# A change to a kernel

A Trainium2 kernel in raw Bass. Each change is traced through the code before it is run; then its result is given, and at the end why.

## The inputs

From the reference program:

~~~python
D_MODEL = 1024
BATCH = 1
SEQ = 128
DEPTH = 1
DEC_BATCH = 1
DEC_SEQ = 1024
PAST_LEN = 128
GRID_W = 64
RWKV_HEADS = 8
RWKV_HEAD_DIM = 64
RWKV_WIDTH = RWKV_HEADS * RWKV_HEAD_DIM
DECAY_LORA = 64
ICLR_LORA = 64
GATE_LORA = 128
N_DIRS = 2
FOURIER_GROUPS = 4
FOURIER_GROUP_DIM = 128
FOURIER_WIDTH = FOURIER_GROUPS * FOURIER_GROUP_DIM
N_BRANCHES = 2
D_FF = 2816
N_MOD = 9
NORM_EPS = 1e-6
GN_EPS = 64e-5
OFF_WD = 3 * RWKV_WIDTH
OFF_AD = OFF_WD + N_DIRS * DECAY_LORA
OFF_GD = OFF_AD + N_DIRS * ICLR_LORA
OFF_F = OFF_GD + GATE_LORA
OFF_GATE = OFF_F + FOURIER_WIDTH
PROJ_W = OFF_GATE + N_BRANCHES * D_MODEL
kernel_name = "hybrid_rwkv7_fnet_macaron_diffusion_step"
_drawn_inputs = setup_inputs
def setup_inputs(seed: int = 0) -> dict:
    key = jax.random.key(seed)
    ks = iter(jax.random.split(key, 40))
    nrm = lambda shape, s: jax.random.normal(next(ks), shape, jnp.float32) * s
    L, D = DEPTH, D_MODEL
    st_shape = (DEC_BATCH, DEPTH, RWKV_HEADS, RWKV_HEAD_DIM, RWKV_HEAD_DIM)
    conv = nrm((L, 3, 3 * RWKV_WIDTH), 0.2)
    conv = conv.at[:, 1].add(1.0)
    return {
        "x_prompt": nrm((BATCH, SEQ, D), 1.0),
        "x_sample": nrm((DEC_BATCH, DEC_SEQ, D), 1.0),
        "state_rwkv_fwd": nrm(st_shape, 0.5),
        "state_rwkv_bwd": nrm(st_shape, 0.5),
        "c": nrm((DEC_BATCH, D), 1.0),
        "c_ctx": nrm((D,), 1.0),
        "ada_w": nrm((L, D, N_MOD * D), 0.5 * D ** -0.5),
        "ada_b": nrm((L, N_MOD * D), 0.01),
        "norm_w": 1.0 + nrm((L, 3, D), 0.02),
        "ffn1_w13": nrm((L, D, 2 * D_FF), D ** -0.5),
        "ffn1_w2": nrm((L, D_FF, D), D_FF ** -0.5),
        "ffn2_w13": nrm((L, D, 2 * D_FF), D ** -0.5),
        "ffn2_w2": nrm((L, D_FF, D), D_FF ** -0.5),
        "w_in": nrm((L, D, PROJ_W), D ** -0.5),
        "gate_b": nrm((L, N_BRANCHES, D), 0.1),
        "conv_rkv": conv,
        "w0": nrm((L, N_DIRS, RWKV_WIDTH), 2.0) - 2.0,
        "w_up": nrm((L, N_DIRS, DECAY_LORA, RWKV_WIDTH), 0.5 * DECAY_LORA ** -0.5),
        "a0": nrm((L, N_DIRS, RWKV_WIDTH), 0.5),
        "a_up": nrm((L, N_DIRS, ICLR_LORA, RWKV_WIDTH), 0.5 * ICLR_LORA ** -0.5),
        "g_up": nrm((L, GATE_LORA, RWKV_WIDTH), GATE_LORA ** -0.5),
        "k_k": 0.85 + nrm((L, RWKV_WIDTH), 0.1),
        "k_a": 1.0 + nrm((L, RWKV_WIDTH), 0.1),
        "r_k": nrm((L, RWKV_HEADS, RWKV_HEAD_DIM), 0.1),
        "lnx_w": 1.0 + nrm((L, RWKV_WIDTH), 0.02),
        "lnx_b": nrm((L, RWKV_WIDTH), 0.02),
        "w_o_rwkv": nrm((L, RWKV_WIDTH, D), RWKV_WIDTH ** -0.5),
        "w_fourier": nrm((L, FOURIER_WIDTH, D), FOURIER_WIDTH ** -0.5),
        "w_out": nrm((L, D, D), D ** -0.5),
        "final_norm": 1.0 + nrm((D,), 0.02),
    }
def setup_inputs(seed=0):
    import zlib
    import numpy as np
    out = dict(_drawn_inputs(seed))
    spreads = {}
    factors = {'state_rwkv_fwd': 8.0,
     'state_rwkv_bwd': 8.0,
     'gate_b': 7.455,
     'lnx_w': 8.0,
     'lnx_b': 8.0,
     'final_norm': 2.932}
    for name, (base, spread) in spreads.items():
        noise = np.random.default_rng([zlib.crc32(name.encode()), seed]).standard_normal(out[name].shape)
        drawn = base * np.exp(spread * noise) if base else spread * noise
        out[name] = __import__('jax').numpy.asarray(drawn.astype(out[name].dtype))
    for name, factor in factors.items():
        out[name] = (out[name] * factor).astype(out[name].dtype)
    return out
~~~

## The kernel

This version passes the check below. Parts that the changes do not touch are left out, as marked.

~~~python
from contextlib import ExitStack, contextmanager
import numpy as np
import concourse.bass as bass
from concourse import mybir
ALU = mybir.AluOpType
ACT = mybir.ActivationFunctionType
F32 = mybir.dt.float32
F32R = mybir.dt.float32r
P = 128
D = 1024
KT = D // P
T_CTX = 128
T_LAT = 1024
T = T_CTX + T_LAT
CH = 384
NC = T // CH
F_TILES = 2816 // P
HEADS, HD = 8, 64
W = HEADS * HD
CT = W // P
CK = 64
FG, FD = 4, 128
LORA = 64
NTT = T // P
# ... lines 25 to 28 left out
J_WD, J_AD, J_GD, J_F, J_GATE = 12, 13, 14, 15, 19
J_END = 35
# ... lines 31 to 42 left out
class Kit:
# ... lines 44 to 50 left out
        self.gate = self.resident("gate", [P, 3, KT, 2])
        self.ones = self.resident("ones", [P, P])
        self.eps = self.resident("eps", [P, 2])
# ... lines 54 to 56 left out
    def sem(self, name):
        s = self.nc.alloc_semaphore(name)
        self.stage_sems.append(s)
        return s
# ... lines 61 to 66 left out
    def col(self, name, i=0, n=1):
        a = PACK[name][0]
        return self.vec[:, a + i:a + i + n]
# ... lines 70 to 98 left out
class Roots:
    SQ = 3
    def __init__(self, kit, ctx, tag, prev, banks, n_inv):
        self.kit, self.nc, self.prev, self.banks, self.n_inv = kit, kit.nc, prev, banks, n_inv
        buf = lambda name, shape: ctx.enter_context(kit.nc.sbuf_tensor(f"{name}_{tag}", shape, F32))
# ... lines 104 to 108 left out
    def at(self, buf, k, c):
        return buf[:, k, c * CH:(c + 1) * CH]
# ... lines 111 to 114 left out
    def square(self, eng, owner, c, i):
# ... lines 116 to 136 left out
    def root(self, act, c):
# ... lines 138 to 140 left out
    def reciprocal(self, dve, c):
        inv = self.inv[:, c % self.n_inv]
        dve.wait_ge(self.rms_ready, c + 1)
        self.nc.vector.reciprocal(inv, inv).then_inc(self.inv_ready, 1)
        dve.wait_ge(self.inv_ready, c + 1)
class Following(Roots):
    opens = False
    def __init__(self, kit, ctx, n, h_hi, h_lo, prev, banks):
        super().__init__(kit, ctx, f"n{n}", prev, banks, 2)
        self.n, self.h_hi, self.h_lo = n, h_hi, h_lo
        buf = lambda name, shape: ctx.enter_context(kit.nc.sbuf_tensor(f"{name}_n{n}", shape, F32))
# ... lines 152 to 154 left out
        self.xn_ready, self.hi_ready = kit.sem(f"xn_ready_n{n}"), kit.sem(f"hi_ready_n{n}")
        self.full_ready = [kit.sem(f"full_ready_{o}_n{n}") for o in ("act", "pool")]
        self.h_ready = [kit.sem(f"h_ready_{o}_n{n}") for o in ("pool", "dve")]
    def wait_ready(self, pe, c):
        for odd in range(2):
            pe.wait_ge(self.h_ready[odd], KT // 2 * (c + 1))
    def affine(self, c, k, cond):
        return (self.kit.scale[:, self.n, k, cond:cond + 1], self.kit.mod[:, 3 * self.n, k, cond:cond + 1])
    def full_free(self, eng, m):
        if m >= DEEP:
            eng.wait_ge(self.h_ready[(m - DEEP) % 2], (m - DEEP) // 2 + 1)
    def scaled(self, dve, m):
# ... lines 167 to 170 left out
        self.nc.vector.tensor_tensor(self.xn[m % DEEP], self.at(self.kit.x, k, c), self.inv[:, c % 2], ALU.mult)\
            .then_inc(self.xn_ready, 1)
    def low(self, eng, m):
# ... lines 174 to 180 stand in the diff
        for d in range(4):
            add(1, d)
# ... lines 183 to 186 left out
        self.reciprocal(dve, 0)
        add(1, 6)
        add(1, 7)
        for m in range(3):
            self.scaled(dve, m)
            add(2, m)
        add(2, 3)
        self.scaled(dve, 3)
        self.low(dve, 1)
        self.scaled(dve, 4)
        self.scaled(dve, 5)
        self.low(dve, 3)
        add(2, 4)
        self.scaled(dve, 6)
        add(2, 5)
        self.low(dve, 5)
        self.scaled(dve, 7)
# ... lines 204 to 218 stand in the diff
        act.wait_ge(self.xn_ready, m + 1)
        for cond, a, b in segments(c):
            scale, shift = self.affine(c, k, cond)
# ... lines 222 to 224 left out
        if m % 2 == 0:
            self.full_free(act, m)
            for cond, a, b in segments(c):
                scale, shift = self.affine(c, k, cond)
# ... lines 229 to 231 left out
    def scalar(self, act, first_high):
# ... lines 233 to 251 left out
        for m in range(KT, NC * KT):
            if m == KT + 3:
                act.wait_ge(self.xn_ready, KT)
                self.root(act, 2)
            self.high(act, m)
    def odd_full(self, pool, m):
        c, k = divmod(m, KT)
        pool.wait_ge(self.xn_ready, m + 1)
        self.full_free(pool, m)
        for cond, a, b in segments(c):
            ins = self.nc.gpsimd.tensor_scalar(self.full[m % DEEP][:, a:b], self.xn[m % DEEP][:, a:b],
                                               *self.affine(c, k, cond), ALU.mult, ALU.add)
        ins.then_inc(self.full_ready[1], 1)
    def pool(self, pool):
        for i in range(4):
            self.square(pool, 1, 0, i)
        for i in range(3):
            self.square(pool, 1, 1, i)
# ... lines 270 to 276 stand in the diff
            if m in (3, 5, 6, 7):
                self.square(pool, 1, 2, (3, 5, 6, 7).index(m))
    def tensor(self, pe):
        self.stats(pe, 2)
class Opening:
# ... lines 282 to 288 left out
    def __init__(self, kit, ctx, scratch, tag):
        nc = kit.nc
        self.nc = nc
        with ExitStack() as before:
            self.first = before.enter_context(nc.sbuf_tensor("ada_first", [P, 2, 4, 2, D], F32))
# ... lines 294 to 298 left out
        self.kit, self.n, self.h_hi, self.h_lo = kit, 0, h_hi, h_lo
        buf = lambda name, shape: scratch.enter_context(nc.sbuf_tensor(f"{name}_n0", shape, F32))
# ... lines 301 to 316 left out
        self.S = {q: kit.sem(q) for q in names}
# ... lines 318 to 320 left out
    def at(self, buf, k, c):
        return buf[:, k, c * CH:(c + 1) * CH]
# ... lines 323 to 335 left out
        kit = self.kit
# ... lines 337 to 412 left out
    def scalar(self, act, split_weights):
        nc, kit, S = self.nc, self.kit, self.S
# ... lines 415 to 421 left out
        def root(c):
# ... lines 423 to 444 left out
        nc, kit, S = self.nc, self.kit, self.S
# ... lines 446 to 479 left out
        S = self.S
# ... lines 481 to 502 left out
        nc, kit = self.nc, self.kit
# ... lines 504 to 509 left out
        kit = self.kit
# ... lines 511 to 524 left out
    def vector(self, dve, split_weights):
        nc, kit, S = self.nc, self.kit, self.S
        def low(m):
            c, k = divmod(m, KT)
            dve.wait_ge(self.hi_ready, m + 1)
            dve.wait_ge(self.full_ready, m + 1)
            nc.vector.tensor_tensor(self.at(self.h_lo, k, c), self.full[m % DEEP],
                                    self.at(self.h_hi, k, c).bitcast(F32), ALU.subtract).then_inc(self.h_ready, 1)
# ... lines 533 to 538 left out
        def normed(m):
            c, k = divmod(m, KT)
            if m >= DEEP:
                dve.wait_ge(self.hi_ready, m - DEEP + 1)
                dve.wait_ge(self.full_ready, m - DEEP + 1)
            nc.vector.tensor_tensor(self.xn[m % DEEP], self.at(kit.x, k, c), self.inv[:, c], ALU.mult)\
                .then_inc(self.xn_ready, 1)
# ... lines 546 to 556 left out
def hidden_stage(kit, tag, tiles, ku, w_up, w_down, norm, moving, combine, gate, prev=None, after=None):
# ... lines 558 to 571 left out
    part = Part()
    part.tiles, part.pairs, part.up_done, part.x_added, part.g_ready, part.w_ready = \
        tiles, pairs, up_done, x_added, g_ready, w_ready
    with ExitStack() as ctx:
        buf = lambda name, shape, dt=F32: ctx.enter_context(nc.sbuf_tensor(f"{name}_{tag}", shape, dt))
# ... lines 577 to 652 left out
        def scalar(act):
            def high(q, f, slot, pair, first):
# ... lines 655 to 661 left out
            def step(i, par, c, early, last):
# ... lines 663 to 697 left out
        def low(dve, q, f, slot):
            dve.wait_ge(w_hi_ready[q], f + 1)
            nc.vector.tensor_tensor(wlo[q][:, slot], raw_of(q, slot), whi[q][:, slot].bitcast(F32),
                                    ALU.subtract).then_inc(w_ready[q], 1)
# ... lines 702 to 706 left out
        def vector(dve):
# ... lines 708 to 715 left out
            def step(i, par, c, early, last):
# ... lines 717 to 878 left out
def ffn(kit, tag, n, w13, w2, prev=None):
# ... lines 880 to 890 left out
        self.ident, self.pair_ones = self.squares[:, 0], self.squares[:, 1]
# ... lines 892 to 896 left out
def projection(kit, mix, x_saved, cst, kd_sum, streams, v_back, g_last, prev):
# ... lines 898 to 908 left out
    S = {q: kit.sem("wo_" + q) for q in names}
# ... lines 910 to 912 left out
    ORDER = [J_WD, J_AD] + list(range(8, 12)) + list(range(4, 8)) + list(range(0, 4)) + list(range(J_GD, J_END))
    CONV_AT, V_AT, WT, W_AT = 2, 2, 6, 10
    FOLD = 8
    part = lambda c: slice(c * CH, (c + 1) * CH)
# ... lines 917 to 919 left out
    window = lambda p: divmod(p - W_AT, WT) if W_AT <= p < W_AT + WT * CT else (None, None)
# ... lines 921 to 923 left out
    with ExitStack() as ctx:
        buf = lambda name, shape, dt=F32: ctx.enter_context(nc.sbuf_tensor(name, shape, dt))
# ... lines 926 to 934 left out
        row = buf("row_out", [P, 2, T + 4])
# ... lines 936 to 942 left out
        def sync(sp):
            sp.wait_ge(prev.up_done, prev.tiles * 3)
            for p in range(2):
                sp.dma_start(raw[:, p], kit.dram["w_in"][ORDER[p]]).then_inc(loaded[p], 16)
# ... lines 947 to 951 left out
            def load_keys(kc):
# ... lines 953 to 955 left out
                sp.dma_start(kk[:, kc % 2], mix[CT + kc]).then_inc(kk_in[kc % 2], 16)
            def store_operands(ct, d):
                for q, out in enumerate(outs(d)):
                    sp.wait_ge(S["out_ready"], outs_before(ct, d) + q + 1)
                    sp.dma_start(by_chunk(streams[d, q, ct]), out).then_inc(stored[d], 16)
# ... lines 961 to 963 left out
            for p in range(J_END):
                j, par = ORDER[p], p % 2
# ... lines 966 to 971 stand in the diff
                    sp.dma_start(mix[j][:, T_CTX:T], row[:, par, T_CTX + 3:T + 3]).then_inc(row_stored[par], 16)
                else:
# ... lines 974 to 978 left out
                    if J_F <= j < J_GATE:
                        sp.wait_ge(S["fold_step"], FOLD * (j - J_F + 1))
                    sp.dma_start(mix[j], row[:, par, 0:T]).then_inc(row_stored[par], 16)
# ... lines 982 to 997 left out
                if w == 0:
# ... lines 999 to 1004 left out
                    sp.dma_start(k_row, mix[CT + ct]).then_inc(S["k_in"], 16)
                    if ct + 1 < CT:
                        load_keys(ct + 1)
                if w == 3:
# ... lines 1009 to 1011 left out
                    else:
# ... lines 1013 to 1023 stand in the diff
        def scalar(act):
            def high(p, first=False):
# ... lines 1026 to 1029 left out
            def first_weights():
                high(0, True)
                high(1, True)
# ... lines 1033 to 1064 left out
            def square(kc):
# ... lines 1066 to 1069 left out
            def root(kc, c):
# ... lines 1071 to 1132 left out
        def low(dve, p):
            dve.wait_ge(w_hi_ready, p + 1)
            nc.vector.tensor_tensor(wlo[:, p % 2], raw[:, p % 2], whi[:, p % 2].bitcast(F32), ALU.subtract)\
                .then_inc(w_ready, 1)
# ... lines 1137 to 1140 left out
        def vector(dve):
# ... lines 1142 to 1168 left out
            def divide(kc, chunks=range(NC)):
                for c in chunks:
                    m, v = kc * NC + c + 1, sq[:, part(c)]
                    dve.wait_ge(S["kk_rooted"], m)
                    nc.vector.tensor_scalar(v, v, 1e-12, None, ALU.max).then_inc(S["kk_guarded"], 1)
                    dve.wait_ge(S["kk_guarded"], m)
                    nc.vector.reciprocal(v, v).then_inc(S["kk_inverted"], 1)
                    dve.wait_ge(S["kk_inverted"], m)
                    nc.vector.tensor_tensor(kk[:, kc % 2, part(c)], kk[:, kc % 2, part(c)], v, ALU.mult)\
                        .then_inc(S["kk_ready"], 1)
# ... lines 1179 to 1207 left out
            def fold(p):
                tt, n = nc.vector.tensor_tensor, FOLD * (ORDER[p] - J_F)
                halves = row[:, p % 2, T_CTX:T].rearrange("p (h r c) -> p h r c", h=2, c=GRID // 2)
                left, right = halves[:, 0], halves[:, 1]
                apart, together = edges[:, 0], edges[:, 1]
                dve.wait_ge(evicted, p * 3 + 3)
                if n:
                    dve.wait_ge(S["fold_step"], n)
                tt(apart, halves[:, :, 1:8, 0], halves[:, :, 15:8:-1, 0], ALU.subtract).then_inc(S["fold_step"], 1)
                tt(together, halves[:, :, 1:8, 0], halves[:, :, 15:8:-1, 0], ALU.add).then_inc(S["fold_step"], 1)
                tt(left[:, 0, 1:32], left[:, 0, 1:32], right[:, 0, 31:0:-1], ALU.subtract).then_inc(S["fold_step"], 1)
                tt(left[:, 1:16, 1:32], left[:, 1:16, 1:32], right[:, 15:0:-1, 31:0:-1], ALU.subtract)\
                    .then_inc(S["fold_step"], 1)
                dve.wait_ge(S["fold_step"], n + 3)
                for half, src in ((left, apart), (right, together)):
                    nc.vector.tensor_copy(half.rearrange("p (k r) c -> p k r c", k=2)[:, :, 1:8, 0], src)\
                        .then_inc(S["fold_step"], 1)
                nc.vector.scalar_tensor_tensor(right[:, 0, 1:32], right[:, 0, 1:32], 2.0, left[:, 0, 31:0:-1], ALU.mult,
                                               ALU.add).then_inc(S["fold_step"], 1)
                dve.wait_ge(S["fold_step"], n + 4)
                nc.vector.scalar_tensor_tensor(right[:, 1:16, 1:32], right[:, 1:16, 1:32], 2.0, left[:, 15:0:-1, 31:0:-1],
                                               ALU.mult, ALU.add).then_inc(S["fold_step"], 1)
# ... lines 1230 to 1239 stand in the diff
                    convolve(p)
                if p == W_AT - 1:
                    divide(0)
                ct, w = window(p)
                if w == 0 and ct + 1 < CT:
                    scale(ct + 1)
                if w == 1:
                    add_up(ct, 1)
# ... lines 1248 to 1256 stand in the diff
                    products(ct, 0)
        def gpsimd(pool):
            norm.pool(pool)
            pool.wait_ge(saved, 16 * KT)
            for ct in range(CT):
# ... lines 1262 to 1264 left out
                r = row[:, (V_AT + ct) % 2]
# ... lines 1266 to 1286 left out
        def tensor(pe):
# ... lines 1288 to 1300 left out
            def sums(kc, c):
# ... lines 1302 to 1354 left out
def scans(kit, cst, streams, v_rows, n_blocks, x_blocks, o, g_last, states_in, states_out, prev):
    nc = kit.nc
    NU = 2 * NTT
# ... lines 1358 to 1364 stand in the diff
    bkv_loaded = [kit.sem(f"sc_bkv_loaded{p}") for p in range(BKV)]
    x_out = [kit.sem(f"sc_x_out{p}") for p in range(2)]
    n_in = [kit.sem(f"sc_n_in{p}") for p in range(2)]
    x_in = [kit.sem(f"sc_x_in{p}") for p in range(2)]
# ... lines 1369 to 1372 left out
    with ExitStack() as ctx:
        buf = lambda name, shape, dt=F32: ctx.enter_context(nc.sbuf_tensor("sc_" + name, shape, dt))
        nkr = buf("nkr", [P, NKR, 2, CT, 2, 2, CK])
        n45 = buf("n45", [P, 2, 2, HEADS, CK])
        xy16 = buf("xy16", [P, 2, 2, HEADS, CK])
# ... lines 1378 to 1388 left out
        live = lambda k: 0 <= k < NU
# ... lines 1390 to 1392 left out
        slots = range(-4, NU + 1)
# ... lines 1394 to 1400 left out
        diagonal = lambda v: v.rearrange("p (g r) -> p g r", g=2)[:, :, 0:8 * BL].rearrange(
            "p g (s t) -> p g s t", t=BL)[:, :, :, 0:8]
        matrix = lambda v: v[:, 0:BL * BL].rearrange("p (s t) -> p s t", t=BL)
# ... lines 1404 to 1406 left out
        def blocks_of(k, c, b):
# ... lines 1408 to 1413 stand in the diff
        def load_bkv(sp, k):
# ... lines 1415 to 1421 left out
        def load_unit(sp, k):
            if live(k):
                if k >= AR:
                    sp.wait_ge(S["z_done"], 2 * (k - AR) + 2)
                load_ar(sp, k)
                if k >= BKV:
                    sp.wait_ge(S["full7"], f7(k - BKV, "kb1"))
                load_bkv(sp, k)
# ... lines 1430 to 1441 stand in the diff
                    sp.wait_ge(S["turned_block"], k + 1)
                    sp.dma_start(x_blocks[k].rearrange("w p f -> p w f"), lane_x[:, k % 2, :, 0:BL * BL]).then_inc(x_out[k % 2], 16)
                if m >= 0:
                    load_unit(sp, m + 5)
                k = m + 2
                if live(k):
# ... lines 1448 to 1460 stand in the diff
                    sp.dma_start(states_out[d], z[:, 0, d]).then_inc(S["states_out"], 16)
            sp.wait_ge(S["states_out"], 32)
            prev.rows_out(sp)
        def gpsimd(pool):
# ... lines 1465 to 1470 left out
            nc.gpsimd.memset(xy16[:], 0.0).then_inc(S["preset"], 1)
            nc.gpsimd.memset(n45[:], 0.0).then_inc(S["preset"], 1)
# ... lines 1473 to 1481 stand in the diff
                                        g_last[:, m % 2, :, 2 * (m // 2) + c:2 * (m // 2) + c + 1]
                                        .broadcast_to([P, CT, HD]), ALU.mult).then_inc(S["zg_ready"], 1)
            def blocks_out(k):
                pool.wait_ge(S["am_ready"], 4 * k + 4)
                for c in range(1 if k < 2 else 2):
                    for b in range(4):
                        pool.dma_start(*blocks_of(k, c, b)).then_inc(S["n_out"], 16)
# ... lines 1489 to 1506 stand in the diff
        def scalar(act):
            copy = lambda out, src: nc.scalar.activation(out, src, ACT.Copy)
            def turn_block(k):
                act.wait_ge(S["lane_step"], LANE * (k + 1))
                copy(matrix(lane_x[:, k % 2, 1]).rearrange("p t s -> p s t"), matrix(lane_x[:, k % 2, 0]))\
                    .then_inc(S["turned_block"], 1)
            def from6(n, q, out):
                act.wait_ge(S["full6"], f6(n, q))
                copy(out, bank[6][:]).then_inc(S["free6"], 1)
            def from7(n, q, out):
                act.wait_ge(S["full7"], f7(n, q))
                copy(out, bank[7][:]).then_inc(S["free7"], 1)
            def corrected(m, c):
                act.wait_ge(S["u_done"], 2 * m + c + 1)
                copy(uv[half(c), m % 2, :, 0, c], bank[0][half(c), 0:CT * HD].rearrange("p (c i) -> p c i", c=CT))\
                    .then_inc(S["u_act"], 1)
            def level(k, w):
                act.wait_ge(S["am_ready"], 4 * k + 4)
                if k >= 2:
                    act.wait_ge(S["full6"], f6(k - 2, ("q4", "q5")[w]))
# ... lines 1527 to 1536 left out
            def values(n):
                act.wait_ge(S["full7"], f7(n, "v"))
# ... lines 1539 to 1541 left out
                ins.then_inc(S["free7"], 1)
            def turned_keys(n, c):
                act.wait_ge(S["full7"], f7(n, f"kb{c}"))
                copy(kb[:, n % 2, :, c], bank[7][:].rearrange("p (c i) -> p c i", c=CT)).then_inc(S["free7"], 1)
            for m in slots:
                n = m + 1
# ... lines 1548 to 1554 stand in the diff
                    act.wait_ge(S["preset"], 7)
                if live(m + 2):
                    turn_block(m + 2)
                if live(m):
                    corrected(m, 0)
                if live(n):
# ... lines 1561 to 1566 stand in the diff
                if live(m):
                    corrected(m, 1)
# ... lines 1569 to 1583 left out
        def vector(dve):
            tt = nc.vector.tensor_tensor
            dve.wait_ge(S["masks_in"], 16)
# ... lines 1587 to 1589 left out
            def plus_one(n, q):
                dve.wait_ge(S["full6"], f6(n, q))
                tt(q_plus[:], eights(bank[6][:]), masks[:, M_EYE].rearrange("p (h t) -> p h t", h=1)
                   .broadcast_to([P, HEADS, CK]), ALU.add).then_inc(S["free6"], 1)
# ... lines 1594 to 1597 left out
            def masked(k, r, e):
                dve.wait_ge(S["am_done"], 2 * k + r + 1)
                tt(nkr[:, k % NKR, e, 2 * r:2 * r + 2].rearrange("p x c m t -> p (x c) (m t)"),
                   bank[4 + e][:].rearrange("p (x f) -> p x f", x=4),
                   masks[:, M_WITHIN].rearrange("p (x f) -> p x f", x=1).broadcast_to([P, 4, 2 * CK]),
                   ALU.mult).then_inc(S["am_ready"], 1)
# ... lines 1604 to 1612 left out
            def row(k, s):
                L, base = 7 - s, LANE * k
                N, X = diagonal(lane_n[:, k % 2]), diagonal(lane_x[:, k % 2, 0])
                if s == 6:
                    if k == 0:
                        dve.wait_ge(S["preset"], 7)
                    dve.wait_ge(n_in[k % 2], 16 * (k // 2 + 1))
                    if k >= 2:
                        dve.wait_ge(x_out[k % 2], 16 * (k // 2))
                    nc.vector.tensor_copy(X[:, :, 6, 7:8], N[:, :, 6, 7:8]).then_inc(S["lane_step"], 1)
                    return
                done = base + 2 * (6 - s) - 1
                p = prod[:, 0:2 * L * L].rearrange("p (g t j) -> p g t j", g=2, t=L)
                dve.wait_ge(S["lane_step"], done)
                tt(p, N[:, :, s:s + 1, s + 1:8].broadcast_to([64, 2, L, L]),
                   X[:, :, s + 1:8, s + 1:8].rearrange("p g j t -> p g t j"), ALU.mult).then_inc(S["lane_step"], 1)
                dve.wait_ge(S["lane_step"], done + 1)
                nc.vector.tensor_reduce(X[:, :, s, s + 1:8], p, mybir.AxisListType.X, ALU.add)\
                    .then_inc(S["lane_step"], 1)
            def corner(k, step):
                done = LANE * k + 13 + step
                N, X = matrix(lane_n[:, k % 2]), matrix(lane_x[:, k % 2, 0])
                p = prod[:].rearrange("p (i t j) -> p i t j", i=8, t=8)
                dve.wait_ge(S["lane_step"], done)
                if step == 0:
                    ins = tt(p, N[:, 0:8, 8:16].rearrange("p i (t j) -> p i t j", t=1).broadcast_to([64, 8, 8, 8]),
                             X[:, 8:16, 8:16].rearrange("p (i j) t -> p i t j", i=1).broadcast_to([64, 8, 8, 8]),
                             ALU.mult)
                elif step == 2:
                    ins = tt(p, X[:, 0:8, 0:8].rearrange("p i (t j) -> p i t j", t=1).broadcast_to([64, 8, 8, 8]),
                             half_way[:].rearrange("p (i j) t -> p i t j", i=1).broadcast_to([64, 8, 8, 8]), ALU.mult)
                else:
# ... lines 1645 to 1651 stand in the diff
                if live(k):
                    masked(k, 0, 0)
                if live(m):
                    corrected(m, 0)
                if live(k):
                    masked(k, 0, 1)
# ... lines 1658 to 1686 left out
        def tensor(pe):
# ... lines 1688 to 1790 left out
            for m in slots:
# ... lines 1792 to 1835 left out
                if live(n):
# ... lines 1837 to 1844 left out
                    pe.wait_ge(S["free6"], f6(n, "x64"))
# ... lines 1846 to 1853 left out
                if live(n):
                    if n:
                        pe.wait_ge(S["u_act"], 2 * n)
                        pe.wait_ge(S["u_dve"], 2 * n)
# ... lines 1858 to 1862 left out
    part = Part()
    part.engines(sync, scalar, vector, gpsimd, tensor)
    return part
def head_norm(kit, cst, mix, o, kd_sum, o_hi, o_lo, waves):
    nc = kit.nc
    s = {q: kit.sem("hn_" + q) for q in (
        "loaded", "mean_done", "centered", "rk_ones", "rk_ready", "squared", "var_done", "rooted", "inverted", "scaled",
# ... lines 1870 to 1881 stand in the diff
        bank = lambda m, q: kit.banks[4 * (m % 2) + q][:, 0:CH]
        waves_bank = lambda u: kit.banks[4 * (u % 2) + 3]
        def skewed(stages):
            for t in range(steps + max(lag for lag, _ in stages)):
                for lag, piece in stages:
                    if 0 <= t - lag < steps:
# ... lines 1888 to 1899 stand in the diff
            sp.dma_start(waves.dft[:], kit.dram["dft_latents"]).then_inc(s["dft_in"], 16)
        def tensor(pe):
            def sums(m):
                if m >= 2:
                    pe.wait_ge(s["rooted"], m - 1)
                nc.tensor.matmul(bank(m, 0), cst.pair_ones, at(o, m), start=True, stop=True).then_inc(s["mean_done"], 1)
            def variance(m):
# ... lines 1907 to 1913 stand in the diff
                nc.tensor.matmul(bank(m, 1), rk_ones[:, ct_of(m)], at(kd_sum, m), start=True, stop=True)\
                    .then_inc(s["bonus_done"], 1)
            def gate(m):
                if m >= 2:
                    pe.wait_ge(s["gated"], m - 1)
                elif m == 0:
                    pe.wait_ge(s["loaded"], 32)
                nc.tensor.matmul(bank(m, 2), g_up[:, ct_of(m) * P:(ct_of(m) + 1) * P], gd[:, part(m)],
                                 start=True, stop=True).then_inc(s["gate_done"], 1)
            def channels(u):
# ... lines 1924 to 1933 left out
                for q in range(FG):
# ... lines 1935 to 1937 left out
                    if u > 2:
                        i, odd = (u - 3) % 4, (u - 3) // 4
                        ins = nc.tensor.matmul(out[:, q * FD:(q + 1) * FD],
# ... lines 1941 to 1947 stand in the diff
                act.wait_ge(s["rk_ready"], m + 1)
                nc.scalar.activation(at(r, m), at(o, m), ACT.Square).then_inc(s["squared"], 1)
            def root(m):
                act.wait_ge(s["var_done"], m + 1)
                nc.scalar.activation(at(r, m), bank(m, 0), ACT.Sqrt, scale=1.0 / HD, bias=kit.eps[:, 1:2])\
                    .then_inc(s["rooted"], 1)
            def affine(m):
                act.wait_ge(s["scaled"], m + 1)
                nc.scalar.activation(at(r, m), at(o, m), ACT.Identity, scale=kit.col("lnx_w", ct_of(m)),
                                     bias=kit.col("lnx_b", ct_of(m))).then_inc(s["affine"], 1)
            def high(m):
                act.wait_ge(s["gated"], m + 1)
                nc.scalar.activation(at(o_hi, m), at(o, m), ACT.Copy).then_inc(s["hi_ready"], 1)
            def channels(u):
# ... lines 1962 to 1969 left out
                elif u == 2:
                    ins = nc.scalar.activation(waves.g_left[0:2, :], src[0:2, :], ACT.Copy)
# ... lines 1972 to 1988 stand in the diff
                nc.vector.tensor_tensor(at(v, m), bank(m, 1), at(v, m), ALU.mult).then_inc(s["bonus_v"], 1)
            def gated(m):
# ... lines 1991 to 2004 stand in the diff
                nc.gpsimd.tensor_tensor(at(v, m), at(v, m), at(r, m), ALU.add).then_inc(s["with_bonus"], 1)
            def low(m):
# ... lines 2007 to 2013 stand in the diff
    return part_of
# ... lines 2015 to 2017 left out
        buf = lambda name, shape: before.enter_context(nc.sbuf_tensor(name, shape, F32))
# ... lines 2019 to 2026 left out
def fourier(kit, waves, f_hi, f_lo, x_saved, prev):
# ... lines 2028 to 2031 left out
    with ExitStack() as ctx:
        buf = lambda name, shape, dt=F32: ctx.enter_context(nc.sbuf_tensor(name, shape, dt))
# ... lines 2034 to 2040 left out
        ORDER = [4, 5, 6, 7, 0, 1, 2, 3]
# ... lines 2042 to 2147 left out
    part = Part()
    part.engines(sync, scalar, vector, gpsimd, tensor)
    part.s, part.before = s, prev.s
# ... lines 2151 to 2154 left out
        self.kit, self.nc, self.mix = kit, kit.nc, mix
# ... lines 2156 to 2187 left out
def final_norm(kit, out, prev):
    nc = kit.nc
    scaled, stored = kit.sem("fn_scaled"), kit.sem("fn_stored")
# ... lines 2191 to 2193 left out
        at = norm.at
# ... lines 2195 to 2235 left out
def program(nc, dram, y_out, states_out):
    scratch = lambda name, shape, dt=F32: nc.dram_tensor(name, shape, dt).ap()
    mix, x_saved = scratch("mix", (J_END, P, T)), scratch("x_saved", (KT, P, T))
    streams, v_back = scratch("streams", (2, 4, CT, P, T)), scratch("v_back", (CT, P, T))
    n_blocks = scratch("n_blocks", (2 * NTT, HEADS, 2, 4, 16, 16))
    x_blocks = scratch("x_blocks", (2 * NTT, 2, 64, 256))
    with ExitStack() as ctx:
        kit = Kit(nc, ctx, dram)
        mixer = ExitStack()
        with ExitStack() as decays:
            with kit.stage():
                first = ffn(kit, "ffn1", 0, "ffn1_w13", "ffn1_w2")
                cst = Constants(kit, mixer)
                o, kd_sum = kit.x[:, 0:CT], kit.x[:, CT:KT]
# ... lines 2250 to 2305 left out
def kernel(x_prompt, x_sample, state_rwkv_fwd, state_rwkv_bwd, c, c_ctx, ada_w, ada_b, norm_w, ffn1_w13, ffn1_w2,
# ... lines 2307 to 2315 left out
    pair_ones = np.kron(np.eye(2, dtype=np.float32), np.ones((HD, HD), np.float32))
# ... lines 2317 to 2347 left out
~~~

## The check

Each version is built for the chip and then run in the instruction-level simulator with its race detector on. The run must end, and the outputs must be finite and agree with the reference within bounds. A version can fail by a data race, a semaphore race, a deadlock, NaN or inf, wrong values, a read of memory that it has not written, or a refusal by the build. The simulator fills memory that was never written with NaN and refuses most reads of bytes that still belong to an earlier tile. The race detector takes semaphore waits and drains, with what follows from them, as order. Queue order serves between TensorE's matmuls and transposes, except in the row-tile case below; on another engine it does not order a compute instruction's write after an earlier compute instruction's read, whatever the distance. It also counts as data races, when nothing orders them, two engines on one PSUM bank and 32-partition quadrant, reads included; two matmuls from different row tiles of one tiling mode into one bank and quadrant; and two Pool instructions in which different Q7 cores both read or both write the same 16 partitions, the cores being counted from each operand's start partition. A wait on an engine's compute instruction covers its earlier compute instructions. Most reads of SBUF or PSUM bytes last written under another tensor's name are refused, padding included.

## Change 1, to the kernel above

~~~diff
--- before.py
+++ after.py
@@ -174,7 +174,7 @@
         c, k = divmod(m, KT)
         eng.wait_ge(self.hi_ready, m + 1)
         eng.wait_ge(self.full_ready[m % 2], m // 2 + 1)
-        engine = self.nc.vector if m % 2 else self.nc.gpsimd
+        engine = self.nc.vector if m % 2 or m >= KT else self.nc.gpsimd
         engine.tensor_tensor(self.at(self.h_lo, k, c), self.full[m % DEEP], self.at(self.h_hi, k, c).bitcast(F32),
                              ALU.subtract).then_inc(self.h_ready[m % 2], 1)
     def beside_vector(self, dve, add):
@@ -204,15 +204,19 @@
         add(2, 6)
         add(2, 7)
     def vector(self, dve):
+        self.reciprocal(dve, 1)
         self.low(dve, 7)
+        dve.wait_ge(self.h_ready[0], KT // 2)
         for m in range(KT, NC * KT):
-            if m % KT == 0:
-                if m > KT:
-                    dve.wait_ge(self.xn_ready, KT)
-                self.reciprocal(dve, m // KT)
+            if m == 2 * KT:
+                self.low(dve, m - 2)
+                self.low(dve, m - 1)
+                dve.wait_ge(self.xn_ready, KT)
+                self.reciprocal(dve, 2)
             self.scaled(dve, m)
-            if (m - 2) % 2 and m - 2 > KT - 1:
+            if KT <= m - 2 < 2 * KT - 2 or m - 2 >= 2 * KT:
                 self.low(dve, m - 2)
+        self.low(dve, NC * KT - 2)
         self.low(dve, NC * KT - 1)
     def high(self, act, m):
         c, k = divmod(m, KT)
@@ -270,7 +274,7 @@
         for m in range(NC * KT):
             if m % 2:
                 self.odd_full(pool, m)
-            else:
+            elif m < KT:
                 self.low(pool, m)
             if m == 1:
                 self.square(pool, 1, 1, 3)
@@ -966,6 +970,11 @@
                 if p + 2 < J_END:
                     sp.wait_ge(w_ready, p + 1)
                     sp.dma_start(raw[:, par], kit.dram["w_in"][ORDER[p + 2]]).then_inc(loaded[par], 16)
+                ct, w = window(p)
+                if w == 4:
+                    store_operands(ct, 1)
+                if w == (4 if ct == CT - 1 else 5):
+                    store_operands(ct, 0)
                 if conv_index(p) is not None:
                     sp.wait_ge(conv_done, conv_index(p) + 1)
                     sp.dma_start(mix[j][:, 0:T_CTX], row[:, par, 1:T_CTX + 1]).then_inc(row_stored[par], 16)
@@ -1013,11 +1022,6 @@
                         rows_stored(11)
                         sp.wait_ge(v_stored[1], 32)
                     sp.dma_start(r_row, mix[ct]).then_inc(S["r_in"], 16)
-                ct, w = window(p)
-                if w == 4:
-                    store_operands(ct, 1)
-                if w == (4 if ct == CT - 1 else 5):
-                    store_operands(ct, 0)
         def rows_out(sp):
             for par in range(2):
                 sp.wait_ge(row_stored[par], rows_before(par, J_END))
@@ -1230,10 +1234,10 @@
             for d in range(2):
                 nc.vector.memset(g_pad[:, d, :, 0:1], 1.0).then_inc(S["pads"], 1)
             for p in range(J_END):
+                if p and J_F <= ORDER[p - 1] < J_GATE:
+                    fold(p - 1)
                 if 2 <= p + 1 < J_END:
                     low(dve, p + 1)
-                if p and J_F <= ORDER[p - 1] < J_GATE:
-                    fold(p - 1)
                 if p == W_AT - 2:
                     scale(0)
                 if conv_index(p) is not None:
@@ -1248,9 +1252,9 @@
                 if w == 2:
                     add_up(ct, 0)
                 if w == 3 and ct + 1 < CT:
-                    divide(ct + 1, (0, 1))
+                    divide(ct + 1, (0,))
                 if w == 4 and ct + 1 < CT:
-                    divide(ct + 1, (2,))
+                    divide(ct + 1, (1, 2))
                 if w == 4:
                     products(ct, 1)
                 if w == (4 if ct == CT - 1 else 5):
@@ -1358,7 +1362,7 @@
     AR, BKV, NKR = 6, 5, 5
     BL = 16
     names = ("masks_in", "preset", "states_in", "states_out", "am_done", "am_ready", "n_out", "n45_ready",
-             "n_out_act", "lane_step", "turned_block", "full6", "free6", "full7", "free7", "u_done", "u_act", "u_dve", "z_done",
+             "n_out_act0", "n_out_act1", "lane_step", "turned_block", "full6", "free6", "full7", "free7", "u_done", "u_act", "u_dve", "z_done",
              "z_ready", "zg_ready", "o_done", "o_ready", "a_done", "a_out", "wa_done", "wa_out", "wy_done")
     S = {q: kit.sem("sc_" + q) for q in names}
     ar_loaded = [kit.sem(f"sc_ar_loaded{p}") for p in range(AR)]
@@ -1408,6 +1412,10 @@
             at = 64 * c + BL * b
             return (n_blocks[k, :, c, b].rearrange("h s t -> s h t"),
                     nkr[at:at + BL, k % NKR, :, :, c, 0, BL * b:BL * b + BL].rearrange("s e x t -> s (e x) t"))
+        def inverses_of(k, c, b):
+            at = 64 * c + BL * b
+            return (xy16[at:at + BL, k % 2, :, :, BL * b:BL * b + BL].rearrange("s w h t -> s (w h) t"),
+                    x_blocks[k].rearrange("w (h c b) (s t) -> c b s (w h) t", c=2, b=4, t=BL)[c, b])
         def load_ar(sp, k):
             for q in range(2):
                 sp.dma_start(*ar_of(k, q)).then_inc(ar_loaded[k % AR], 16)
@@ -1430,12 +1438,15 @@
         def first_loads(sp):
             load_unit(sp, 0)
             sp.dma_start(masks[:], kit.dram["masks"]).then_inc(S["masks_in"], 16)
+            load_unit(sp, 1)
+            load_unit(sp, 2)
             for d in range(2):
                 sp.dma_start(z[:, 1, d], states_in[d]).then_inc(S["states_in"], 16)
         prev.follow_loads = first_loads
         def sync(sp):
-            for k in range(1, 5):
-                load_unit(sp, k)
+            sp.wait_ge(n_in[0], 16)
+            load_unit(sp, 3)
+            load_unit(sp, 4)
             for m in slots:
                 k = m + 2
                 if live(k):
@@ -1448,13 +1459,9 @@
                     sp.wait_ge(x_out[k % 2], 16 * (k // 2 + 1))
                     if k >= 2:
                         sp.wait_ge(S["full7"], f7(k - 2, "y32"))
-                    for c in range(2):
+                    for c in range(2 if k else 1):
                         for b in range(4):
-                            at = 64 * c + BL * b
-                            sp.dma_start(xy16[at:at + BL, k % 2, :, :, BL * b:BL * b + BL]
-                                         .rearrange("s w h t -> s (w h) t"),
-                                         x_blocks[k].rearrange("w (h c b) (s t) -> c b s (w h) t", c=2, b=4, t=BL)[c, b]
-                                         ).then_inc(x_in[k % 2], 16)
+                            sp.dma_start(*inverses_of(k, c, b)).then_inc(x_in[k % 2], 16)
                 if m in (1, 2):
                     d = m - 1
                     sp.wait_ge(S["z_ready"], 2 * d + 2)
@@ -1473,9 +1480,9 @@
             pool.wait_ge(S["preset"], 5)
             for p in range(2):
                 nc.gpsimd.memset(lane_x[:, p, 0, 0:BL * (BL + 1):BL + 1], 1.0).then_inc(S["preset"], 1)
-            pool.wait_ge(S["masks_in"], 16)
-            pool.wait_ge(S["states_in"], 32)
             def grown(m, c):
+                if m == 0 and c == 0:
+                    pool.wait_ge(S["states_in"], 32)
                 if m or c:
                     pool.wait_ge(S["z_ready"], 2 * m + (1 if c else -1))
                 nc.gpsimd.tensor_tensor(zg[:, c], z_of(m),
@@ -1489,18 +1496,17 @@
             def lanes_in(k):
                 pool.wait_ge(S["n_out"], 64 * (k + 1) if k < 2 else 128 * k)
                 if k < 2:
-                    pool.wait_ge(S["n_out_act"], 64 * (k + 1))
+                    pool.wait_ge(S[f"n_out_act{k}"], 64)
                 if k >= 2:
                     pool.wait_ge(S["lane_step"], LANE * (k - 1))
                 pool.dma_start(lane_n[:, k % 2, 0:BL * BL], n_blocks[k].rearrange("h c b s t -> (h c b) (s t)"))\
                     .then_inc(n_in[k % 2], 16)
-            grown(0, 0)
             for m in slots:
                 if live(m):
                     grown(m, 1)
                 if live(m + 4):
                     blocks_out(m + 4)
-                if 0 < m + 1 < NU:
+                if live(m + 1):
                     grown(m + 1, 0)
                 if live(m + 4):
                     lanes_in(m + 4)
@@ -1548,7 +1554,7 @@
                 if m + 4 < 2:
                     act.wait_ge(S["am_ready"], 4 * (m + 4) + 4)
                     for b in range(4):
-                        act.dma_start(*blocks_of(m + 4, 1, b)).then_inc(S["n_out_act"], 16)
+                        act.dma_start(*blocks_of(m + 4, 1, b)).then_inc(S[f"n_out_act{m + 4}"], 16)
                 if live(m - 1) and first_visit(m - 1):
                     outputs(m - 1)
                 if m + 2 == 0:
@@ -1561,6 +1567,10 @@
                     from7(n, "y", y[:].rearrange("p h t -> p (h t)"))
                 if live(m + 2):
                     level(m + 2, 0)
+                if m + 2 == 0:
+                    act.wait_ge(x_out[0], 16)
+                    for b in range(4):
+                        act.dma_start(*inverses_of(0, 1, b)).then_inc(x_in[0], 16)
                 if live(n):
                     from6(n, "x32", x_wide[:].rearrange("p h t -> p (h t)"))
                     from7(n, "y32", y_wide[:].rearrange("p h t -> p (h t)"))
@@ -1645,7 +1655,17 @@
                     ins = nc.vector.tensor_reduce(half_way[:] if step == 1 else X[:, 0:8, 8:16], p,
                                                   mybir.AxisListType.X, ALU.add)
                 ins.then_inc(S["lane_step"], 1)
-            for m in slots:
+            def lanes(l):
+                for s in range(6, -1, -1):
+                    row(l, s)
+                for step in range(4):
+                    corner(l, step)
+            for k in range(3):
+                for r, e in ((0, 0), (0, 1), (1, 0), (1, 1)):
+                    masked(k, r, e)
+            lanes(0)
+            lanes(1)
+            for m in slots[3:]:
                 n, l, k = m + 1, m + 3, m + 4
                 if live(m - 1) and not first_visit(m - 1):
                     outputs(m - 1)
@@ -1870,12 +1890,14 @@
         "affine", "bonus_done", "bonus_v", "with_bonus", "gate_done", "gated", "hi_ready", "lo_ready",
         "f_in", "dft_in", "g_done", "g_ready")}
     r_loaded, v_loaded = ([kit.sem(f"hn_{q}_loaded{ct}") for ct in range(CT)] for q in "rv")
+    r_first = [kit.sem(f"hn_r_first{c}") for c in range(NC)]
     with ExitStack() as ctx:
         buf = lambda name, shape, dt=F32: ctx.enter_context(nc.sbuf_tensor(name, shape, dt))
         r, v = buf("hn_r", [P, CT, T]), buf("hn_v", [P, CT, T])
         gd, g_up = buf("hn_gd", [P, T]), buf("hn_g_up", [P, W])
         rk_ones = buf("hn_rk_ones", [P, CT, P])
         f, cs = buf("fo_f", [P, FG, T]), buf("fo_cs", [P, 2 * FD])
+        one_root = buf("hn_one_root", [P, 1])
         steps = CT * NC
         ct_of, part = (lambda m: m // NC), (lambda m: slice(m % NC * CH, m % NC * CH + CH))
         at = lambda a, m: a[:, ct_of(m), part(m)]
@@ -1888,12 +1910,16 @@
                         piece(t - lag)
         def sync(sp):
             for ct in range(CT):
-                sp.dma_start(r[:, ct], mix[ct]).then_inc(r_loaded[ct], 16)
+                if ct == 0:
+                    for c in range(NC):
+                        sp.dma_start(r[:, 0, part(c)], mix[0][:, part(c)]).then_inc(r_first[c], 16)
+                else:
+                    sp.dma_start(r[:, ct], mix[ct]).then_inc(r_loaded[ct], 16)
+                sp.dma_start(v[:, ct], mix[2 * CT + ct]).then_inc(v_loaded[ct], 16)
                 if ct == 0:
                     sp.dma_start(g_up[:], kit.dram["g_up"]).then_inc(s["loaded"], 16)
                     sp.dma_start(gd[:], mix[J_GD]).then_inc(s["loaded"], 16)
-                sp.dma_start(v[:, ct], mix[2 * CT + ct]).then_inc(v_loaded[ct], 16)
-                if ct == 0:
+                if ct == 1:
                     sp.dma_start(cs[:], kit.dram["dft_features"]).then_inc(s["f_in"], 16)
                     sp.dma_start(f[:], mix[J_F:J_GATE].rearrange("c p t -> p c t")).then_inc(s["f_in"], 16)
             sp.dma_start(waves.dft_ctx[:], kit.dram["dft_context"]).then_inc(s["dft_in"], 16)
@@ -1907,7 +1933,7 @@
                 pe.wait_ge(s["squared"], m + 1)
                 nc.tensor.matmul(bank(m, 0), cst.pair_ones, at(r, m), start=True, stop=True).then_inc(s["var_done"], 1)
             def bonus(m):
-                pe.wait_ge(s["rk_ones"], CT)
+                pe.wait_ge(s["rk_ones"], ct_of(m) + 1)
                 pe.wait_ge(s["rk_ready"], m + 1)
                 if m >= 2:
                     pe.wait_ge(s["bonus_v"], m - 1)
@@ -1941,7 +1967,7 @@
                                                f[:, q, T_CTX + 512 * (1 - odd):][:, i * P:(i + 1) * P],
                                                cs[:, odd * FD:(odd + 1) * FD], start=True, stop=True)
                 ins.then_inc(s["g_done"], 1)
-            skewed([(0, sums), (1, bonus), (1, variance), (2, gate), (2, channels)])
+            skewed([(0, sums), (1, bonus), (1, variance), (2, gate), (3, channels)])
         def scalar(act):
             def square(m):
                 act.wait_ge(s["centered"], m + 1)
@@ -1972,17 +1998,16 @@
                 else:
                     ins = nc.scalar.activation(waves.g[:, u - 3], src[:], ACT.Copy)
                 ins.then_inc(s["g_ready"], 1)
-            skewed([(0, square), (1, root), (2, channels), (2, affine), (3, high)])
+            nc.scalar.activation(one_root[:], kit.eps[:, 0:1], ACT.Sqrt)
+            skewed([(0, square), (1, root), (2, affine), (3, channels), (3, high)])
         def vector(dve):
             def center(m):
                 dve.wait_ge(s["mean_done"], m + 1)
                 nc.vector.scalar_tensor_tensor(at(o, m), bank(m, 0), -1.0 / HD, at(o, m), ALU.mult, ALU.add)\
                     .then_inc(s["centered"], 1)
-            def normed(m):
+            def inverse(m):
                 dve.wait_ge(s["rooted"], m + 1)
                 nc.vector.reciprocal(at(kd_sum, m), at(r, m)).then_inc(s["inverted"], 1)
-                dve.wait_ge(s["inverted"], m + 1)
-                nc.vector.tensor_tensor(at(o, m), at(o, m), at(kd_sum, m), ALU.mult).then_inc(s["scaled"], 1)
             def bonus(m):
                 dve.wait_ge(s["bonus_done"], m + 1)
                 dve.wait_ge(v_loaded[ct_of(m)], 16)
@@ -1991,14 +2016,17 @@
                 dve.wait_ge(s["with_bonus"], m + 1)
                 dve.wait_ge(s["gate_done"], m + 1)
                 nc.vector.tensor_tensor(at(o, m), bank(m, 2), at(v, m), ALU.mult).then_inc(s["gated"], 1)
-            skewed([(0, center), (2, bonus), (3, gated), (1, normed)])
+            skewed([(0, center), (2, bonus), (3, gated), (1, inverse)])
         def gpsimd(pool):
-            for ct in range(CT):
-                nc.gpsimd.tensor_scalar(rk_ones[:, ct], cst.pair_ones, kit.col("r_k", ct), None, ALU.mult)\
-                    .then_inc(s["rk_ones"], 1)
             def weighted(m):
-                pool.wait_ge(r_loaded[ct_of(m)], 16)
+                pool.wait_ge(r_loaded[ct_of(m)] if ct_of(m) else r_first[m], 16)
                 nc.gpsimd.tensor_tensor(at(kd_sum, m), at(r, m), at(kd_sum, m), ALU.mult).then_inc(s["rk_ready"], 1)
+                if m % NC == 0:
+                    nc.gpsimd.tensor_scalar(rk_ones[:, ct_of(m)], cst.pair_ones, kit.col("r_k", ct_of(m)), None, ALU.mult)\
+                        .then_inc(s["rk_ones"], 1)
+            def normed(m):
+                pool.wait_ge(s["inverted"], m + 1)
+                nc.gpsimd.tensor_tensor(at(o, m), at(o, m), at(kd_sum, m), ALU.mult).then_inc(s["scaled"], 1)
             def with_bonus(m):
                 pool.wait_ge(s["affine"], m + 1)
                 pool.wait_ge(s["bonus_v"], m + 1)
@@ -2007,7 +2035,7 @@
                 pool.wait_ge(s["hi_ready"], m + 1)
                 nc.gpsimd.tensor_tensor(at(o_lo, m), at(o, m), at(o_hi, m).bitcast(F32), ALU.subtract)\
                     .then_inc(s["lo_ready"], 1)
-            skewed([(0, weighted), (2, with_bonus), (3, low)])
+            skewed([(0, weighted), (2, with_bonus), (3, low), (1, normed)])
     part_of = Part()
     part_of.engines(sync, scalar, vector, gpsimd, tensor)
     part_of.s, part_of.steps = s, steps
~~~

### Trace

1. Hunks in order.
- a. `Following.low`: engine for even m ≥ KT becomes VectorE; `h_lo`, `h_ready`.
- b. `Following.vector`: reciprocals moved, all lows from m = 8 on DVE; `h_ready[0]`, `xn_ready`.
- c. `Following.pool`: low only for even m < 8.
- d. projection sync: `store_operands` moves ahead of the row stores; `out_ready`, `stored`.
- e. projection vector: `fold(p-1)` before `low(p+1)`; `divide` chunks regrouped.
- f. scans: `n_out_act` split in two; `inverses_of`; units 1, 2 move to `first_loads`; SP waits `n_in[0]`; half of unit 0's inverses go to ScalarE; `x_in[0]`, `x_out[0]`.
- g. scans Pool: `masks_in` wait dropped, `states_in` wait moved into `grown`, `grown(0,0)` moved to m = -1.
- h. scans vector: units 0 to 2 masked, lanes 0 and 1 done ahead; loop from `slots[3:]`.
- i. head_norm: `r_first`, load order, `one_root`, `rk_ones` built lazily, `normed` moved to Pool, `channels` lag 3.

2. Hunks a to c. `h_ready[0]` now takes four Pool increments (m = 0, 2, 4, 6) and then DVE ones. Can the two mix? `dve.wait_ge(self.h_ready[0], KT // 2)` stands before low(8), so Pool's four come first. Lows on DVE: in the loop 8 to 13 (m = 10 to 15), 14 and 15 at m = 16, 16 to 21 (m = 18 to 23), then 22, 23. Each appears once and in order; even totals 12, odd totals 12, equal to `wait_ready` at c = 2.

3. Cycle? low(14) needs `full_ready[0]` ≥ 8 from `high(14)`, whose `full_free` needs low(14 − DEEP). `reciprocal(dve, 1)` was reached after low(7) and now comes before it; root(1) on ScalarE is left out, so a dependence on low(7) is not shown. reciprocal(2) keeps `xn_ready` ≥ KT against readers of `inv[:, 0]`.

4. Hunk d. Windows: W_AT = 10, WT = 6, so w = 4 falls on p = 14, 20, 26, 32 and w = 5 on p = 15, 21, 27. SP now waits for `out_ready` before storing row p. Does `products` at p need row p stored? DVE reaches `products(ct, 1)` inside trip p; `fold(p)` comes in trip p + 1, and SP's wait `fold_step` for row p now comes after `out_ready`, which is the DVE's own order. Fourier tiles sit at ORDER positions 15 to 18 (J_GD at 14), so at p = 15 SP waits products(0,0), then fold(15): consistent. Later uses of `ct, w` keep the same values. The producers of `out_ready` are left out.

5. Hunk e. `fold(p-1)` waits `evicted` ≥ 3p, which needs weights p − 1, readied in trip p − 2. `low(p+1)` afterwards only delays tile p + 1. `divide` still runs chunks 0, 1, 2 in order, with counts m = 3kc + 1, 2, 3; `kk_ready` reaches 3kc + 2 one trip later, at w = 4, before `products`. Whether an ACT or PE step before that point needs chunk 1 is in left-out lines.

6. Hunk f, semaphores. `n_out_act0` and `n_out_act1` each get 4 × 16 = 64, the waited value. `x_in[0]` for k = 0 gets 64 from SP and 64 from ScalarE, total 128 as before; a wait for 128 needs all eight DMAs, as the Trainium skill's page "DMA: Bandwidth & Descriptors" says only the full count means landed. Unit 2's increments come after SP's `full7` wait for y32 of unit 0. ScalarE's `x_out[0]` ≥ 16: the next increment (k = 2) follows `turned_block` ≥ 3, issued by ScalarE itself at m = 0, after this wait at m = −2. The memset of `xy16` is covered by `act.wait_ge(S["preset"], 7)` in the same trip.

7. SP's `wait_ge(n_in[0], 16)`. The first 16 comes from `lanes_in(0)`, needing `am_ready` ≥ 4, so unit 0 only. Can the second increment, from `lanes_in(2)`, race this wait? `lanes_in(2)` waits `lane_step` ≥ LANE and `n_out` ≥ 256; neither passes through SP's queue, since units 0 to 2 are loaded in `first_loads`. Pool's trip m = −2 holds only `blocks_out(2)` and `lanes_in(2)`. So nothing orders SP's wait before the step to 32. The wait is monotone: reaching 32 needs `lane_step`, which followed the DVE's wait for 16, so the first increment always meets it and the data is landed either way. This remains the weakest new wait.

8. Hunk h. DVE: masked(0..2), lanes(0), lanes(1), then m = −1 gives k = 3, l = 2: no gap, since slots[3:] starts at −1. `am_ready` and `lane_step` counts keep their order. masked(2) needs `am_done` ≥ 6 from PE slot −2; could PE need lanes(0) earlier? x_in of unit 0 arrives at SP's and ScalarE's m = −2 and serves n = 0 at m = −1. lanes(1) needs `lanes_in(1)`: `n_out` ≥ 128 and `n_out_act1`, issued by ScalarE at m = −3 before `turn_block(0)`. lanes(0) needs `lanes_in(0)` only. SP's units 3, 4 follow `n_in[0]`. PE's order inside a slot and other DVE work of slots −4 to −2 are left out; `plus_one(n)` starts at m = −1. NKR = 5 holds units 0 to 2.

9. Hunk g. `grown(0,0)` at m = −1 waits `states_in` ≥ 32, both DMAs, before reading z; `grown(0,1)` follows with `z_ready` ≥ 1. `zg_ready` order is unchanged. No printed Pool line reads `masks`.

10. Hunk i, `normed` on Pool. It writes `at(o, m)`, read by square(m): `inverted` follows `rooted`, a later ScalarE instruction. `inverse` writes `kd_sum`, read by PE bonus(m), issued before variance(m), covered through `var_done` and `rooted`. Pool's low(m) and with_bonus are covered by `hi_ready` and `affine`. Operands are SBUF from partition 0. Order: Pool at t issues with_bonus(t−2), needing affine(t−2), needing normed(t−2) from Pool's t − 1. low(t−3) needs high(t−3), gated(t−3), with_bonus(t−3): earlier. DVE gated(t−3) precedes inverse(t−1) and needs only Pool's trip t − 1. PE gate(t−2) needs gated(t−4). ScalarE channels(t−3) needs PE channels(t−3) in the same trip, after variance(t−1), which needs square(t−1): earlier. No cycle.

11. `channels` at lag 3: loop runs t to 14, u to 11, complete. Bank 4(u%2)+3 is used by nothing else here. `rk_ones`: built at m = 0, 3, 6, 9; bonus(m) waits ct + 1. `r_first[m]` is indexed only for m = 0 to 2; square overwrites r after `rk_ready`. `r_loaded[0]` is never incremented and no printed line waits on it. `one_root` is written once from `eps`, never read, 4 bytes. Five new semaphores less one; the total cannot be formed.

12. No printed line gives a certain fault. The riskiest new points are SP's `n_in[0]` wait, closed by the `lane_step` wait in `lanes_in`, and the shared `h_ready[0]`, closed by the `KT // 2` wait. A possible semaphore race ranks first among residual risks, a deadlock in the scan prologue second. The forecast is a pass.

Verdict before the run: it passes the check (chance of passing: 60 in 100).

### Result

The version passed the check. It also gave the right result on a Trainium2 chip.

## Why change 1 passed

A near version failed with a semaphore race:

~~~text
SemaphoreRace: Pool (I-5647) waits for semaphore $214 sc_n_out_act >= 64, which can be met by Activation (I-1777) (incremented it to 16), Activation (I-1778) (incremented it to 32), Activation (I-1779) (incremented it to 48), Activation (I-1780) (incremented it to 64) and also by Activation (I-1778) (incremented it to 32), Activation (I-1779) (incremented it to 48), Activation (I-1780) (incremented it to 64), Activation (I-1782) (incremented it to 80): on hardware the wait may pass after either.
~~~

From that version to this one:

~~~diff
--- before.py
+++ after.py
@@ -1363,5 +1363,5 @@
     BL = 16
     names = ("masks_in", "preset", "states_in", "states_out", "am_done", "am_ready", "n_out", "n45_ready",
-             "n_out_act", "lane_step", "turned_block", "full6", "free6", "full7", "free7", "u_done", "u_act", "u_dve", "z_done",
+             "n_out_act0", "n_out_act1", "lane_step", "turned_block", "full6", "free6", "full7", "free7", "u_done", "u_act", "u_dve", "z_done",
              "z_ready", "zg_ready", "o_done", "o_ready", "a_done", "a_out", "wa_done", "wa_out", "wy_done")
     S = {q: kit.sem("sc_" + q) for q in names}
@@ -1497,5 +1497,5 @@
                 pool.wait_ge(S["n_out"], 64 * (k + 1) if k < 2 else 128 * k)
                 if k < 2:
-                    pool.wait_ge(S["n_out_act"], 64 * (k + 1))
+                    pool.wait_ge(S[f"n_out_act{k}"], 64)
                 if k >= 2:
                     pool.wait_ge(S["lane_step"], LANE * (k - 1))
@@ -1555,5 +1555,5 @@
                     act.wait_ge(S["am_ready"], 4 * (m + 4) + 4)
                     for b in range(4):
-                        act.dma_start(*blocks_of(m + 4, 1, b)).then_inc(S["n_out_act"], 16)
+                        act.dma_start(*blocks_of(m + 4, 1, b)).then_inc(S[f"n_out_act{m + 4}"], 16)
                 if live(m - 1) and first_visit(m - 1):
                     outputs(m - 1)
~~~

The weak place is Pool's read of `n_blocks[k]` in `lanes_in`, after ScalarE's DMAs `blocks_of(m + 4, 1, b)`. DVE now masks units 0 to 2 before `lanes(0)`, so `am_ready` reaches 8 without passing the `n_in[0]` wait in `row`. ScalarE can then issue unit 1's four DMAs while unit 0's four are in flight.

On one shared semaphore, 64 is four increments of 16 from either batch. The message shows this: Pool's I-5647 is met by I-1777 to I-1780, or by I-1778 to I-1780 with I-1782, likely unit 1's first DMA. `n_blocks[0]` could then be read before I-1777 lands.

The rule comes from the Trainium skill's page "DMA: Bandwidth & Descriptors": DMAs in flight on one semaphore can fill each other's count, and completion is not in issue order. The message agrees. The near version on a chip: not run.

`pool.wait_ge(S[f"n_out_act{k}"], 64)` holds, because each semaphore receives only its own unit's 4 × 16.

The original kernel shared `n_out_act` and passed. There unit 1 was masked in the trip of lane 0, likely finishing after `dve.wait_ge(n_in[k % 2], ...)`, which follows Pool's wait; that order is left out. `n_out` stays safe shared, since Pool waits for 64 before issuing `blocks_out(1)`.

The trace in hindsight. Step 6 held the deciding count, 4 × 16 = 64 per semaphore, but never tied the split to the early masking of step 8; step 12 ranked other waits as riskiest.

Step 4: "w = 5 on p = 15, 21, 27" omits p = 33, where `store_operands` is not called. Step 8: "lanes(0) needs `lanes_in(0)` only" is false; `row` also waits there for `preset` ≥ 7, which Pool's memsets meet before its slot loop. Step 10: "needs only Pool's trip t − 1" is false; `gated` also waits on `gate_done`, from PE's trip t − 1, so no cycle forms.

Step 4's "keep the same values" and steps 3, 5 and 8 rested on left-out lines. The run settles those deadlock doubts, and the detector accepted SP's `n_in[0]` wait of step 7.

To carry over. When a reordering lets a second batch of DMAs start earlier, check every semaphore that both batches increment: a wait for the first batch's total is sound only if the second batch's increments are ordered after that wait or after the first batch's increments, or if each batch has its own semaphore.
